# A change to a kernel

A Trainium2 kernel in raw Bass for eight cores. Each change is traced through the code before it is run; then its result is given, and at the end why.

## The reference

~~~python
import jax, jax.numpy as jnp
from jax import lax
import numpy as np
D_MODEL = 1024
BATCH = 32
SEQ = 2048
DEPTH = 2
HEAD_DIM = 64
N_Q_HEADS = 16
N_KV_HEADS = 4
GQA_GROUP = N_Q_HEADS // N_KV_HEADS
ATTN_WIDTH = N_Q_HEADS * HEAD_DIM
KV_WIDTH = N_KV_HEADS * HEAD_DIM
WINDOW = 128
BLOCK = WINDOW
CONV_WIDTH = D_MODEL
CONV_K = 3
D_FF = 4 * D_MODEL
RMS_EPS = 1e-6
NEG_INF = -1e30
IN_SPLIT_SIZES = (ATTN_WIDTH, KV_WIDTH, KV_WIDTH, CONV_WIDTH, CONV_WIDTH, CONV_WIDTH, D_MODEL, D_MODEL)
IN_COLS = sum(IN_SPLIT_SIZES)
kernel_name = "hybrid_swa_sink_alibi_shortconv_gated_block"
def rmsnorm(x, g):
    xf = x.astype(jnp.float32)
    y = xf * lax.rsqrt(jnp.mean(xf * xf, axis=-1, keepdims=True) + RMS_EPS)
    return (y * g.astype(jnp.float32)).astype(x.dtype)
def alibi_slopes():
    h = np.arange(1, N_Q_HEADS + 1, dtype=np.float32)
    return jnp.asarray(np.power(np.float32(2.0), -8.0 * h / N_Q_HEADS), dtype=jnp.float32)
def sliding_window_sink_attention(q, k, v, sinks):
    B, S = q.shape[0], q.shape[1]
    nblk = S // BLOCK
    qb = q.reshape(B, nblk, BLOCK, N_KV_HEADS, GQA_GROUP, HEAD_DIM)
    kb = k.reshape(B, nblk, BLOCK, N_KV_HEADS, HEAD_DIM)
    vb = v.reshape(B, nblk, BLOCK, N_KV_HEADS, HEAD_DIM)
    pad = ((0, 0), (1, 0), (0, 0), (0, 0), (0, 0))
    k_band = jnp.concatenate([jnp.pad(kb[:, :-1], pad), kb], axis=2)
    v_band = jnp.concatenate([jnp.pad(vb[:, :-1], pad), vb], axis=2)
    qb = jnp.moveaxis(qb, 1, 0)
    k_band = jnp.moveaxis(k_band, 1, 0)
    v_band = jnp.moveaxis(v_band, 1, 0)
    r = jnp.arange(BLOCK)[:, None]
    j = jnp.arange(2 * BLOCK)[None, :]
    dist = BLOCK + r - j
    in_window = (dist >= 0) & (dist < WINDOW)
    slopes = alibi_slopes().reshape(N_KV_HEADS, GQA_GROUP)
    bias = -slopes[:, :, None, None] * dist.astype(jnp.float32)[None, None]
    sink = sinks.astype(jnp.float32).reshape(1, N_KV_HEADS, GQA_GROUP, 1, 1)
    scale = HEAD_DIM ** -0.5
    def one_block(args):
        qi, ki, vi, i = args
        s = jnp.einsum('bqhgd,bkhd->bhgqk', qi, ki, preferred_element_type=jnp.float32) * scale + bias
        valid = in_window & ((i - 1) * BLOCK + j >= 0)
        s = jnp.where(valid, s, NEG_INF)
        m = jnp.maximum(jnp.max(s, axis=-1, keepdims=True), sink)
        p = jnp.exp(s - m)
        denom = jnp.sum(p, axis=-1, keepdims=True) + jnp.exp(sink - m)
        return jnp.einsum('bhgqk,bkhd->bqhgd', (p / denom).astype(vi.dtype), vi)
    out = lax.map(one_block, (qb, k_band, v_band, jnp.arange(nblk)))
    return jnp.moveaxis(out, 0, 1).reshape(B, S, ATTN_WIDTH)
def gated_short_conv(b_gate, c_gate, u, conv_w, conv_b):
    y = c_gate * u
    z = lax.conv_general_dilated(
        y, conv_w[:, None, :], window_strides=(1,), padding=[(CONV_K - 1, 0)],
        dimension_numbers=('NWC', 'WIO', 'NWC'), feature_group_count=CONV_WIDTH)
    return b_gate * (z + conv_b)
def setup_inputs(seed: int = 0) -> dict:
    key = jax.random.key(seed)
    ks = jax.random.split(key, 18)
    f32 = jnp.float32
    nrm = lambda k, shape, s: jax.random.normal(k, shape, f32) * s
    return {
        "x": nrm(ks[0], (BATCH, SEQ, D_MODEL), 1.0),
        "g_mix": 1.0 + nrm(ks[1], (DEPTH, D_MODEL), 0.02),
        "w_in": nrm(ks[2], (DEPTH, D_MODEL, IN_COLS), D_MODEL ** -0.5),
        "b_gates": nrm(ks[3], (DEPTH, 2 * D_MODEL), 0.02),
        "sinks": nrm(ks[4], (DEPTH, N_Q_HEADS), 1.0),
        "w_attn_out": nrm(ks[5], (DEPTH, ATTN_WIDTH, D_MODEL), ATTN_WIDTH ** -0.5),
        "conv_w": nrm(ks[6], (DEPTH, CONV_K, CONV_WIDTH), CONV_K ** -0.5),
        "conv_b": nrm(ks[7], (DEPTH, CONV_WIDTH), 0.02),
        "w_conv_out": nrm(ks[8], (DEPTH, CONV_WIDTH, D_MODEL), CONV_WIDTH ** -0.5),
        "w_o": nrm(ks[9], (DEPTH, D_MODEL, D_MODEL), D_MODEL ** -0.5),
        "g_mlp": 1.0 + nrm(ks[10], (DEPTH, D_MODEL), 0.02),
        "w_up": nrm(ks[11], (DEPTH, D_MODEL, D_FF), D_MODEL ** -0.5),
        "w_down": nrm(ks[12], (DEPTH, D_FF, D_MODEL), D_FF ** -0.5),
        "g_final": 1.0 + nrm(ks[13], (D_MODEL,), 0.02),
    }
def reference(x, g_mix, w_in, b_gates, sinks, w_attn_out, conv_w, conv_b, w_conv_out, w_o,
              g_mlp, w_up, w_down, g_final):
    B, S, _ = x.shape
    split_idx = list(np.cumsum(IN_SPLIT_SIZES)[:-1])
    for l in range(DEPTH):
        h = rmsnorm(x, g_mix[l])
        proj = jnp.einsum('bsd,dc->bsc', h, w_in[l])
        q, k, v, cb, cc, cu, ga, gc = jnp.split(proj, split_idx, axis=-1)
        q = q.reshape(B, S, N_Q_HEADS, HEAD_DIM)
        k = k.reshape(B, S, N_KV_HEADS, HEAD_DIM)
        v = v.reshape(B, S, N_KV_HEADS, HEAD_DIM)
        y_attn = jnp.einsum('bse,ed->bsd', sliding_window_sink_attention(q, k, v, sinks[l]), w_attn_out[l])
        y_conv = jnp.einsum('bse,ed->bsd', gated_short_conv(cb, cc, cu, conv_w[l], conv_b[l]), w_conv_out[l])
        gate_a = jax.nn.sigmoid(ga + b_gates[l, :D_MODEL])
        gate_c = jax.nn.sigmoid(gc + b_gates[l, D_MODEL:])
        merged = gate_a * y_attn + gate_c * y_conv
        x = x + jnp.einsum('bsd,de->bse', merged, w_o[l])
        h2 = rmsnorm(x, g_mlp[l])
        u = jnp.square(jax.nn.relu(jnp.einsum('bsd,df->bsf', h2, w_up[l])))
        x = x + jnp.einsum('bsf,fd->bsd', u, w_down[l])
    return rmsnorm(x, g_final)
~~~

## The kernel

This version passes the check below.

~~~python
import numpy as np
import ml_dtypes
import concourse.bass as bass
import concourse.mybir as mybir
from concourse.bass_utils import run_bass_kernel_spmd
F32 = mybir.dt.float32
BF16 = mybir.dt.bfloat16
AF = mybir.ActivationFunctionType
ALU = mybir.AluOpType
D = 1024
KC = 8
T = 512
NBLK = 4
L_FULL = 2
SEQ = 2048
N_CORES = 8
NQH = 16
HD = 64
EPS = 1e-6
NWSLOT = 5
NPSB = 8
SPASS = (1, 2, 0, 1, 2)
XP = 4
WP = 4
TDMA = 3
OQ, OK_, OV, OCB, OCC, OCU, OGA, OGC = 0, 1024, 1280, 1536, 2560, 3584, 4608, 5632
HE = [0, 1, 2, 3, 8, 9, 10, 11]
HO = [4, 5, 6, 7, 12, 13, 14, 15]
def _win_perm():
    cols = []
    for c in range(8):
        cols += list(range(OQ + HE[c] * 64, OQ + HE[c] * 64 + 64))
        cols += list(range(OQ + HO[c] * 64, OQ + HO[c] * 64 + 64))
    cols += list(range(OK_, OK_ + 256))
    cols += list(range(OV, OV + 256))
    for i in range(8):
        cols += list(range(OCC + 128 * i, OCC + 128 * i + 128))
        cols += list(range(OCU + 128 * i, OCU + 128 * i + 128))
        cols += list(range(OCB + 128 * i, OCB + 128 * i + 128))
        cols += list(range(OGC + 128 * i, OGC + 128 * i + 128))
    cols += list(range(OGA, OGA + 1024))
    return np.asarray(cols, dtype=np.int64)
MQ, MKV, MC, MGA = 0, 1024, 1536, 5632
def _tile_catalogue():
    t = [("win", 0, MQ, 512), ("win", 0, MQ + 512, 512), ("win", 0, MKV, 512)]
    t += [("win", 0, MC + 512 * i, 512) for i in range(8)]
    t += [("wco", 0, 512 * jg, 512) for jg in range(2)]
    for jg in range(2):
        t += [("win", 0, MGA + 512 * jg, 512), ("wao", 0, 512 * jg, 512)]
    t += [("wo", 0, 512 * og, 512) for og in range(2)]
    t += [("wup", 0, 512 * fg, 512) for fg in range(8)]
    t += [("wdn", 1024 * kq, 512 * og, 512) for og in range(2) for kq in range(4)]
    return t
T512 = _tile_catalogue()
TIDX = {k: i for i, k in enumerate(T512)}
class Prog:
    ENG = ["pe", "act", "dve", "pool", "sp"]
    def __init__(self):
        self.q = {e: [] for e in self.ENG}
        self.cnt = {}
        self.seen = {e: {} for e in self.ENG}
        self.lastw = {}
        self.readers = {}
    def op(self, eng, fn, reads=(), writes=(), inc=True, dma=None):
        deps = {}
        def add(t):
            if t is None:
                return
            s, v = t
            if v > deps.get(s, 0):
                deps[s] = v
        for r in reads:
            add(self.lastw.get(r))
        for w in writes:
            add(self.lastw.get(w))
            rd = self.readers.get(w)
            if rd:
                for s, v in rd.items():
                    add((s, v))
        waits = []
        seen = self.seen[eng]
        for s, v in deps.items():
            if s == "pe" and eng == "pe":
                continue
            if v > seen.get(s, 0):
                waits.append((s, v))
                seen[s] = v
        if dma is not None:
            self.cnt[dma] = self.cnt.get(dma, 0) + 16
            tok = (dma, self.cnt[dma])
            incspec = (dma, 16)
        elif inc:
            self.cnt[eng] = self.cnt.get(eng, 0) + 1
            tok = (eng, self.cnt[eng])
            incspec = (eng, 1)
        else:
            tok = (eng, self.cnt.get(eng, 0) + 1)
            incspec = None
        self.q[eng].append((waits, fn, incspec))
        for r in reads:
            rd = self.readers.setdefault(r, {})
            if tok[1] > rd.get(tok[0], 0):
                rd[tok[0]] = tok[1]
        for w in writes:
            self.lastw[w] = tok
            self.readers[w] = {}
        return tok
    def final_wait(self, eng, toks):
        waits = []
        for s, v in toks:
            if v > self.seen[eng].get(s, 0):
                waits.append((s, v))
                self.seen[eng][s] = v
        self.q[eng].append((waits, None, None))
    def sem_keys(self):
        return list(self.cnt.keys())
def build_program(ntiles, depth, tiles_per_seq=4, dbg=None):
    nc = bass.Bass("TRN2", target_bir_lowering=False)
    L = depth
    dt = nc.dram_tensor
    N512 = len(T512)
    x_d = dt("x", [ntiles, 128, KC * T], F32, kind="ExternalInput").ap()
    out_d = dt("out", [ntiles, 128, KC * T], F32, kind="ExternalOutput").ap()
    w512_d = dt("w512", [L, N512, 128, KC * 512], F32, kind="ExternalInput").ap()
    NPV = L * 64 + 8
    pvec_d = dt("pvec", [128, NPV], F32, kind="ExternalInput").ap()
    sink_d = dt("sinkb", [128, L * 16], F32, kind="ExternalInput").ap()
    etab_d = dt("etab", [128, 2 * 16 * 128], F32, kind="ExternalInput").ap()
    idb_d = dt("identb", [128, 128], BF16, kind="ExternalInput").ap()
    scr512 = dt("wscr512", [L, N512, 128, KC * 512], BF16, kind="Internal").ap()
    sb = nc.alloc_sbuf_tensor
    big = sb("big", [128, 32, T], BF16)
    xT = sb("xT", [128, 2, KC, T], F32)
    hb = sb("hb", [128, KC, T], BF16)
    mbuf = sb("mbuf", [128, KC, T], F32)
    kT = sb("kT", [128, L, 2, 5 * 128], BF16)
    Vt = sb("Vt", [128, L, 5, 4 * 65], BF16)
    etab = sb("etab_s", [128, 2, 16, 128], F32)
    PT = sb("PT", [128, 4, 1024], BF16)
    sexp = sb("sexp", [128, 4, T], F32)
    ccs = sb("ccs", [128, T], F32)
    yb = sb("yb", [128, 2, T + 2], F32)
    zb = sb("zb", [128, 2, T], F32)
    yh = sb("yh", [128, L, 8, 2], F32)
    attn_n = sb("attn_n", [128, 3, D], BF16)
    den = sb("den", [128, 2, 8], F32)
    rden = sb("rden", [128, 2, 8], F32)
    wk = sb("wk", [128, 5, T], F32)
    ssb = sb("ssb", [128, T], BF16)
    mse = sb("mse", [128, T], F32)
    rst = sb("rst", [128, 3, T], F32)
    wbuf = sb("wbuf", [128, NWSLOT, KC, 512], BF16)
    pvec = sb("pvec_s", [128, NPV], F32)
    hbias = sb("hbias", [128, L, 16], F32)
    sexpk = sb("sinkexp", [128, L * 16], F32)
    epsc = sb("epsc", [128, 1], F32)
    identb = sb("identb_s", [128, 128], BF16)
    ones = sb("ones", [128, 128], BF16)
    psf = nc.alloc_psum_tensor("psf", [128, NPSB, 512], F32)
    P = Prog()
    P.sbuf_left = nc.sbuf_bytes_remaining
    def col(name, l, c):
        base = {"g_mix": 0, "g_mlp": 8, "b_ga": 16, "b_gc": 24, "cw0": 32, "cw1": 40, "cw2": 48, "cb": 56}[name]
        o = l * 64 + base + c
        return pvec[:, o:o + 1]
    def gfin(c):
        o = L * 64 + c
        return pvec[:, o:o + 1]
    PV_, SK_, ET_, ID_, ON_, EP_, HBI_ = [("c", i) for i in range(7)]
    def emit_xload(t, pieces=XP, after=()):
        b = t % 2
        n = KC // pieces
        for p in range(pieces):
            P.op("sp", lambda e, t=t, b=b, p=p, n=n: e.dma_start(
                out=xT[:, b, p * n:(p + 1) * n, :].rearrange("q a n -> q (a n)"),
                in_=x_d[t, :, p * n * T:(p + 1) * n * T]),
                reads=after, writes=[("xT", b, p * n + i) for i in range(n)], dma=("xl", b, p))
    P.op("sp", lambda e: e.dma_start(out=pvec[:], in_=pvec_d), writes=[PV_], dma=("cst", 0))
    emit_xload(0, KC)
    X0 = [("xT", 0, KC - 1)]
    P.op("sp", lambda e: e.dma_start(out=sexpk[:], in_=sink_d), reads=X0, writes=[SK_], dma=("cst", 1))
    P.op("sp", lambda e: e.dma_start(out=identb[:], in_=idb_d), reads=X0, writes=[ID_], dma=("cst", 2))
    P.op("sp", lambda e: e.dma_start(out=etab[:].rearrange("p a h q -> p (a h q)"), in_=etab_d), reads=X0, writes=[ET_], dma=("cst", 3))
    P.q["sp"][-1][0].append((("w", 1), 16))
    P.op("dve", lambda e: e.memset(ones[:], 1.0), writes=[ON_])
    P.op("dve", lambda e: e.memset(epsc[:], EPS), writes=[EP_])
    P.op("dve", lambda e: e.memset(Vt[:], 1.0), writes=[("V", l, s) for l in range(L) for s in range(5)])
    for l in range(L):
        P.op("dve", lambda e, l=l: e.tensor_scalar(hbias[:, l, :], pvec[:, l * 64 + 16:l * 64 + 32], 0.5, None, ALU.mult),
             reads=[PV_], writes=[HBI_])
    wtiles = []
    sp_at = []
    cur = {"t": 0}
    def wget(kind, l, r0, c0, ncol):
        i = len(wtiles)
        slot = i % NWSLOT
        res = ("w", slot)
        rd = dict(P.readers.get(res, {}))
        wtiles.append(((kind, l, r0, c0, ncol), slot, rd, cur["t"]))
        fill = i // NWSLOT + 1
        P.lastw[res] = (res, 16 * fill)
        P.readers[res] = {}
        P.cnt[res] = 16 * fill
        if i == 0:
            for p in range(WP - 1):
                P.lastw[("wf", p)] = (("wf", p), 16)
                P.cnt[("wf", p)] = 16
        sp_at.append(len(P.q["sp"]))
        return slot
    def emit_weight_dmas():
        seen = P.seen["pool"]
        q = P.q["pool"]
        st_cnt = {}
        stored = {}
        stores = []
        def need(s, v, waits):
            if v > seen.get(s, 0):
                waits.append((s, v))
                seen[s] = v
        nth = {}
        for i, ((kind, l, r0, c0, ncol), slot, rd, t_) in enumerate(wtiles):
            idx = TIDX[(kind, r0, c0, ncol)]
            scr = scr512[l, idx]
            srcf = w512_d[l, idx]
            key = (l, idx)
            if key not in nth:
                nth[key] = len(nth)
            fill = i // NWSLOT + 1
            waits = []
            for s, v in rd.items():
                need(s, v, waits)
            if i in (1, 2):
                need(("xl", 0, KC // 2 * i - 1), 16, waits)
            if st_cnt.get(slot, 0):
                need(("ws", slot), st_cnt[slot], waits)
            dst = wbuf[:, slot, :, 0:ncol]
            if key in stored:
                need(stored[key][0], stored[key][1], waits)
                s_ = scr.rearrange("p (kc n) -> p kc n", kc=KC)
            else:
                s_ = srcf.rearrange("p (kc n) -> p kc n", kc=KC)
            np_ = WP if i == 0 else 1
            n_ = KC // np_
            for p in range(np_):
                q.append((waits if p == 0 else [], (lambda e, dst=dst, s_=s_, p=p, n_=n_: e.dma_start(
                    out=dst[:, p * n_:(p + 1) * n_, :], in_=s_[:, p * n_:(p + 1) * n_, :])),
                    (("w", slot) if p == np_ - 1 else ("wf", p), 16)))
            if key not in stored and t_ == (1 if nth[key] < 10 else SPASS[nth[key] % len(SPASS)]):
                st_cnt[slot] = st_cnt.get(slot, 0) + 16
                P.cnt[("ws", slot)] = st_cnt[slot]
                stored[key] = (("ws", slot), st_cnt[slot])
                d_ = scr.rearrange("p (kc n) -> p kc n", kc=KC)
                stores.append((sp_at[max(i - 1, 0)], ([(("w", slot), 16 * fill)], (lambda e, dst=dst, d_=d_: e.dma_start(
                    out=d_, in_=dst)), (("ws", slot), 16))))
        for at, item in reversed(stores):
            P.q["sp"].insert(at, item)
    psstate = {"n": 0, "ring": list(range(NPSB))}
    def psget():
        r = psstate["ring"]
        b = r[psstate["n"] % len(r)]
        psstate["n"] += 1
        return b
    rr = {}
    def ring(name, n):
        v = rr.get(name, 0)
        rr[name] = v + 1
        return v % n
    def mm(b, lhsT, rhs, start, stop, reads, inc):
        P.op("pe", lambda e: e.matmul(psf[:, b, :], lhsT, rhs, start=start, stop=stop),
             reads=reads, writes=[("ps", b)], inc=inc)
    def mm_group(b, slot, c0, src):
        for kc in range(KC):
            ap, res = src(kc)
            mm(b, wbuf[:, slot, kc, c0:c0 + 128], ap, kc == 0, kc == KC - 1, [("w", slot), res], kc == KC - 1)
    def mm_outer(bs, slot, src):
        for kc in range(KC):
            ap, res = src(kc)
            p = kc * WP // KC
            wres = ("wf", p) if len(wtiles) == 1 and p < WP - 1 else ("w", slot)
            for c, b in enumerate(bs):
                mm(b, wbuf[:, slot, kc, c * 128:(c + 1) * 128], ap, kc == 0, kc == KC - 1,
                   [wres, res], kc == KC - 1)
    def bigc(i):
        return big[:, i, :]
    H0, Q0, CV0, AT0 = 0, 8, 16, 24
    def s_hb(kc):
        return hb[:, kc, :], ("hb", kc)
    def s_h0(kc):
        return bigc(H0 + kc), ("big", H0 + kc)
    def s_cv(kc):
        return bigc(CV0 + kc), ("big", CV0 + kc)
    def s_at(kc):
        return bigc(AT0 + kc), ("big", AT0 + kc)
    def stat_chunk(xb, kc):
        acc = sexp[:, 0, :]
        if kc == 0:
            P.op("act", lambda e: e.activation(acc, xT[:, xb, kc, :], AF.Square),
                 reads=[("xT", xb, kc)], writes=[("sx", 0)])
            return
        s = 1 + ring("sq", 3)
        P.op("act", lambda e: e.activation(sexp[:, s, :], xT[:, xb, kc, :], AF.Square),
             reads=[("xT", xb, kc)], writes=[("sx", s)])
        if kc == KC - 1:
            P.op("dve", lambda e: e.tensor_tensor(ssb[:], acc, sexp[:, s, :], ALU.add),
                 reads=[("sx", 0), ("sx", s)], writes=[("ssb",)])
        else:
            P.op("dve", lambda e: e.tensor_tensor(acc, acc, sexp[:, s, :], ALU.add),
                 reads=[("sx", 0), ("sx", s)], writes=[("sx", 0)])
    def stat_mm():
        b = psget()
        mm(b, ones[:], ssb[:], True, True, [ON_, ("ssb",)], True)
        return b
    def stat_fin(b, r, power):
        P.op("act", lambda e: e.activation(mse[:], psf[:, b, :], AF.Ln, bias=epsc[:, 0:1], scale=1.0 / D),
             reads=[("ps", b), EP_], writes=[("mse",)])
        P.op("act", lambda e: e.activation(rst[:, r, :], mse[:], AF.Exp, scale=power),
             reads=[("mse",)], writes=[("rst", r)])
    R1, R2, RF = 0, 1, 2
    def norm_chunk(dst, dres, xb, kc, g, r):
        P.op("dve", lambda e: e.scalar_tensor_tensor(dst, xT[:, xb, kc, :], g, rst[:, r, :], ALU.mult, ALU.mult),
             reads=[("xT", xb, kc), ("rst", r), PV_], writes=[dres])
    def h_ahead(xb, kc):
        norm_chunk(hb[:, kc, :], ("hb", kc), xb, kc, col("g_mix", 0, kc), R1)
    def emit_final(t, pieces):
        xb = t % 2
        for kc in range(KC):
            norm_chunk(xT[:, xb, kc, :], ("xT", xb, kc), xb, kc, gfin(kc), RF)
            if (kc + 1) % (KC // pieces) == 0:
                n = KC // pieces
                k0 = kc + 1 - n
                P.op("sp", lambda e, k0=k0, n=n: e.dma_start(
                    out=out_d[t, :, k0 * T:(k0 + n) * T],
                    in_=xT[:, xb, k0:k0 + n, :].rearrange("q a n -> q (a n)")),
                    reads=[("xT", xb, k0 + i) for i in range(n)], dma=("xo", xb, kc))
    fin = []
    for kc in range(KC):
        P.op("dve", lambda e, kc=kc: e.tensor_scalar(hb[:, kc, :], xT[:, 0, kc, :], col("g_mix", 0, kc), None, ALU.mult),
             reads=[("xT", 0, kc), PV_], writes=[("hb", kc)])
        stat_chunk(0, kc)
    def emit_layer(t, l):
        xb = t % 2
        first = (t % tiles_per_seq == 0)
        last_of_seq = (t % tiles_per_seq == tiles_per_seq - 1)
        late = l > 0 or t == 0
        s_h = s_h0 if late else s_hb
        psstate["ring"] = list(range(NPSB))
        def q_evict(b, c):
            if not late:
                P.op("act", lambda e: e.activation(bigc(Q0 + c), psf[:, b, :], AF.Copy, scale=0.125),
                     reads=[("ps", b)], writes=[("big", Q0 + c)])
            else:
                P.op("dve", lambda e: e.scalar_tensor_tensor(bigc(Q0 + c), psf[:, b, :], 0.125, rst[:, R1, :], ALU.mult, ALU.mult),
                     reads=[("ps", b), ("rst", R1)], writes=[("big", Q0 + c)])
        def h_mix(kc):
            norm_chunk(bigc(H0 + kc), ("big", H0 + kc), xb, kc, col("g_mix", l, kc), R1)
        slot = wget("win", l, 0, MQ, 512)
        bs = [psget() for _ in range(4)]
        mm_outer(bs, slot, s_hb)
        if late:
            stat_fin(stat_mm(), R1, -0.5)
            h_mix(0)
            h_mix(1)
        for c in range(4):
            q_evict(bs[c], c)
        if late:
            for kc in range(2, KC):
                h_mix(kc)
        slot = wget("win", l, 0, MQ + 512, 512)
        for c in range(4):
            b = psget()
            mm_group(b, slot, c * 128, s_hb)
            if fin and c == 0:
                stat_fin(stat_mm(), RF, -0.5)
            q_evict(b, 4 + c)
        slot = wget("win", l, 0, MKV, 512)
        for cc_ in range(2):
            b = psget()
            mm_group(b, slot, cc_ * 128, s_hb)
            if late:
                P.op("dve", lambda e, b=b, cc_=cc_: e.tensor_tensor(kT[:, l, cc_, 128:640], psf[:, b, :], rst[:, R1, :], ALU.mult),
                     reads=[("ps", b), ("rst", R1)], writes=[("kT", l, 1 + s_) for s_ in range(4)])
            else:
                P.op("act", lambda e, b=b, cc_=cc_: e.activation(kT[:, l, cc_, 128:640], psf[:, b, :], AF.Copy),
                     reads=[("ps", b)], writes=[("kT", l, 1 + s_) for s_ in range(4)])
        for blk in range(NBLK):
            b = psget()
            for kc in range(KC):
                ap, res = s_h(kc)
                P.op("pe", lambda e, b=b, slot=slot, kc=kc, blk=blk, ap=ap: e.matmul(
                    psf[:, b, 0:256], ap[:, blk * 128:(blk + 1) * 128], wbuf[:, slot, kc, 256:512],
                    start=(kc == 0), stop=(kc == KC - 1)),
                    reads=[("w", slot), res], writes=[("ps", b)], inc=(kc == KC - 1))
            P.op("act", lambda e, b=b, blk=blk: e.activation(
                Vt[:, l, 1 + blk, :].rearrange("p (g d) -> p g d", g=4)[:, :, 0:64],
                psf[:, b, 0:256].rearrange("p (g d) -> p g d", g=4), AF.Copy),
                reads=[("ps", b)], writes=[("V", l, 1 + blk)])
        if fin:
            emit_final(fin.pop(0), XP)
        if t == 0 and l == 0:
            P.op("act", lambda e: e.activation(sexpk[:], sexpk[:], AF.Exp), reads=[SK_], writes=[SK_])
        emit_mix(t, l, s_h, first, last_of_seq)
        psstate["ring"] = list(range(NPSB))
        gq = []
        def ga(j, sg):
            bg = psget()
            mm_group(bg, sg, (j % 4) * 128, s_h)
            gs = ring("gate", 3)
            P.op("act", lambda e: e.activation(wk[:, gs, :], psf[:, bg, :], AF.Tanh, bias=hbias[:, l, j:j + 1], scale=0.5),
                 reads=[("ps", bg), HBI_], writes=[("wk", gs)])
            gq.append(gs)
        def ya(j, sw):
            by = psget()
            mm_group(by, sw, (j % 4) * 128, s_at)
            gs = gq.pop(0)
            ts = 3 + ring("tmpb", 2)
            P.op("dve", lambda e: e.scalar_tensor_tensor(wk[:, ts, :], wk[:, gs, :], 1.0, psf[:, by, :], ALU.add, ALU.mult),
                 reads=[("ps", by), ("wk", gs)], writes=[("wk", ts)])
            P.op("dve", lambda e: e.tensor_tensor(bigc(CV0 + j), wk[:, ts, :], mbuf[:, j, :], ALU.add),
                 reads=[("wk", ts), ("m", j)], writes=[("big", CV0 + j)])
        sgs, sws = {}, {}
        seq = [("g", 0), ("g", 1), ("g", 2)]
        for j in range(8):
            seq.append(("y", j))
            if j + 3 < 8:
                seq.append(("g", j + 3))
        for kind, j in seq:
            if kind == "g":
                if j // 4 not in sgs:
                    sgs[j // 4] = wget("win", l, 0, MGA + 512 * (j // 4), 512)
                ga(j, sgs[j // 4])
            else:
                if j // 4 not in sws:
                    sws[j // 4] = wget("wao", l, 0, 512 * (j // 4), 512)
                ya(j, sws[j // 4])
        def wo_evict(b, j):
            P.op("dve", lambda e: e.scalar_tensor_tensor(xT[:, xb, j, :], psf[:, b, :], 0.5, xT[:, xb, j, :], ALU.mult, ALU.add),
                 reads=[("ps", b), ("xT", xb, j)], writes=[("xT", xb, j)])
            P.op("act", lambda e: e.activation(hb[:, j, :], xT[:, xb, j, :], AF.Copy, scale=col("g_mlp", l, j)),
                 reads=[("xT", xb, j), PV_], writes=[("hb", j)])
        slot = wget("wo", l, 0, 0, 512)
        bs = [psget() for _ in range(4)]
        mm_outer(bs, slot, s_cv)
        for j in range(4):
            wo_evict(bs[j], j)
        slot = wget("wo", l, 0, 512, 512)
        for j in range(4, 8):
            b = psget()
            mm_group(b, slot, (j - 4) * 128, s_cv)
            wo_evict(b, j)
            stat_chunk(xb, j - 4)
        def up_evict(b, f):
            rs = ring("relu", 3)
            P.op("act", lambda e: e.activation(wk[:, rs, :], psf[:, b, :], AF.Relu),
                 reads=[("ps", b)], writes=[("wk", rs)])
            P.op("dve", lambda e: e.tensor_tensor(bigc(f), wk[:, rs, :], wk[:, rs, :], ALU.mult),
                 reads=[("wk", rs)], writes=[("big", f)])
        for fg in range(8):
            slot = wget("wup", l, 0, 512 * fg, 512)
            if fg == 0:
                bs = [psget() for _ in range(4)]
                mm_outer(bs, slot, s_hb)
                for ff in range(4):
                    up_evict(bs[ff], ff)
                continue
            for ff in range(4):
                b = psget()
                mm_group(b, slot, ff * 128, s_hb)
                up_evict(b, 4 * fg + ff)
                if fg == 1:
                    stat_chunk(xb, 4 + ff)
            if fg == 2:
                stat_fin(stat_mm(), R2, -1.0)
        ahead = l == L - 1 and t + 1 < ntiles
        if ahead:
            nxb = (t + 1) % 2
        for og in range(2):
            bs = [psget() for _ in range(4)]
            for kq in range(4):
                slot = wget("wdn", l, 1024 * kq, 512 * og, 512)
                for jj in range(4):
                    for kc in range(KC):
                        f = kq * 8 + kc
                        mm(bs[jj], wbuf[:, slot, kc, jj * 128:(jj + 1) * 128], bigc(f), f == 0, f == 31,
                           [("w", slot), ("big", f)], kc == KC - 1)
                if og == 0 and ahead:
                    if kq == 0:
                        for kc in range(KC):
                            stat_chunk(nxb, kc)
                    if kq == 1:
                        stat_fin(stat_mm(), R1, -0.5)
            if og == 0 and ahead:
                for kc in range(KC):
                    h_ahead(nxb, kc)
            for jj in range(4):
                j = 4 * og + jj
                ts = 3 + ring("tmpb", 2)
                P.op("dve", lambda e, b=bs[jj], ts=ts: e.tensor_tensor(wk[:, ts, :], psf[:, b, :], rst[:, R2, :], ALU.mult),
                     reads=[("ps", bs[jj]), ("rst", R2)], writes=[("wk", ts)])
                P.op("dve", lambda e, ts=ts, j=j: e.tensor_tensor(xT[:, xb, j, :], wk[:, ts, :], xT[:, xb, j, :], ALU.add),
                     reads=[("wk", ts), ("xT", xb, j)], writes=[("xT", xb, j)])
                if l + 1 < L:
                    P.op("act", lambda e, j=j: e.activation(hb[:, j, :], xT[:, xb, j, :], AF.Copy, scale=col("g_mix", l + 1, j)),
                         reads=[("xT", xb, j), PV_], writes=[("hb", j)])
            for j in range(4 * og, 4 * og + 4):
                stat_chunk(xb, j)
    def emit_mix(t, l, s_h, first, last_of_seq):
        psstate["ring"] = [4, 5, 6, 7]
        fill = []
        cv = {"prev": None}
        def emit_cb():
            slot_, i_, s_ = cv["prev"]
            bcb = psget()
            mm_group(bcb, slot_, 256, s_h)
            P.op("dve", lambda e: e.tensor_tensor(bigc(CV0 + i_), psf[:, bcb, :], zb[:, s_, :], ALU.mult),
                 reads=[("ps", bcb), ("z", s_)], writes=[("big", CV0 + i_)])
        cslot = {}
        def conv_c(i):
            cslot[i] = wget("win", l, 0, MC + 512 * i, 512)
            bcc = psget()
            mm_group(bcc, cslot[i], 0, s_h)
            P.op("act", lambda e: e.activation(ccs[:], psf[:, bcc, :], AF.Copy),
                 reads=[("ps", bcc)], writes=[("ccs",)])
        def conv_u(i):
            bcu = psget()
            mm_group(bcu, cslot[i], 128, s_h)
            s = ring("conv", 2)
            if first:
                P.op("dve", lambda e: e.memset(yb[:, s, 0:2], 0.0), writes=[("ybh", s)])
            else:
                P.op("dve", lambda e: e.tensor_copy(yb[:, s, 0:2], yh[:, l, i, :]),
                     reads=[("yh", l, i)], writes=[("ybh", s)])
            P.op("dve", lambda e: e.tensor_tensor(yb[:, s, 2:T + 2], psf[:, bcu, :], ccs[:], ALU.mult),
                 reads=[("ps", bcu), ("ccs",)], writes=[("yb", s)])
            P.op("act", lambda e: e.activation(zb[:, s, :], yb[:, s, 2:T + 2], AF.Identity, bias=col("cb", l, i), scale=col("cw2", l, i)),
                 reads=[("yb", s), PV_], writes=[("z", s)])
            P.op("dve", lambda e: e.scalar_tensor_tensor(zb[:, s, :], yb[:, s, 1:T + 1], col("cw1", l, i), zb[:, s, :], ALU.mult, ALU.add),
                 reads=[("yb", s), ("ybh", s), ("z", s)], writes=[("z", s)])
            P.op("dve", lambda e: e.scalar_tensor_tensor(zb[:, s, :], yb[:, s, 0:T], col("cw0", l, i), zb[:, s, :], ALU.mult, ALU.add),
                 reads=[("yb", s), ("ybh", s), ("z", s)], writes=[("z", s)])
            if not last_of_seq:
                P.op("dve", lambda e: e.tensor_copy(yh[:, l, i, :], yb[:, s, T:T + 2]),
                     reads=[("yb", s)], writes=[("yh", l, i)])
            cv["prev"] = (cslot[i], i, s)
        def gc(j):
            bg = psget()
            mm_group(bg, cslot[j], 384, s_h)
            P.op("act", lambda e: e.activation(mbuf[:, j, :], psf[:, bg, :], AF.Tanh, bias=hbias[:, l, 8 + j:9 + j], scale=0.5),
                 reads=[("ps", bg), HBI_], writes=[("m", j)])
        sws = {}
        def yc(j):
            if j // 4 not in sws:
                sws[j // 4] = wget("wco", l, 0, 512 * (j // 4), 512)
            by = psget()
            mm_group(by, sws[j // 4], (j % 4) * 128, s_cv)
            P.op("dve", lambda e: e.scalar_tensor_tensor(mbuf[:, j, :], mbuf[:, j, :], 1.0, psf[:, by, :], ALU.add, ALU.mult),
                 reads=[("ps", by), ("m", j)], writes=[("m", j)])
        for i in range(8):
            fill.append(lambda i=i: conv_c(i))
            if i > 0:
                fill.append(emit_cb)
            fill.append(lambda i=i: conv_u(i))
            if i < 6:
                fill.append(lambda i=i: gc(i))
        fill.append(emit_cb)
        fill.append(lambda: gc(6))
        fill.append(lambda: gc(7))
        for j in range(8):
            fill.append(lambda j=j: yc(j))
        def F(n):
            for _ in range(n):
                if fill:
                    fill.pop(0)()
        def emit_scores(blk, gp, st):
            kbs = [1] if (first and blk == 0) else [0, 1]
            for kb in kbs:
                slot_k = blk + kb
                for p in range(2):
                    b = 2 * kb + p
                    P.op("pe", lambda e, p=p, b=b, slot_k=slot_k: e.matmul(
                        psf[:, b, :].rearrange("p (a q) -> p a q", a=4),
                        kT[p * 64:(p + 1) * 64, l, gp, slot_k * 128:(slot_k + 1) * 128],
                        big[p * 64:(p + 1) * 64, Q0 + 4 * gp:Q0 + 4 * gp + 4, blk * 128:(blk + 1) * 128],
                        start=True, stop=True),
                        reads=[("kT", l, slot_k)] + [("big", Q0 + 4 * gp + a) for a in range(4)],
                        writes=[("ps", b)], inc=True)
            for kb in kbs:
                sx = [("sx", 2 * kb), ("sx", 2 * kb + 1)]
                P.op("act", lambda e, kb=kb: e.activation(sexp[:, 2 * kb:2 * kb + 2, :], psf[:, 2 * kb:2 * kb + 2, :], AF.Exp),
                     reads=[("ps", 2 * kb), ("ps", 2 * kb + 1)], writes=sx)
                P.op("dve", lambda e, kb=kb: e.tensor_tensor(
                    PT[:, 2 * st + kb, :],
                    sexp[:, 2 * kb:2 * kb + 2, :].rearrange("p a n -> p (a n)"),
                    etab[:, kb, 8 * gp:8 * gp + 8, :].rearrange("p a n -> p (a n)"), ALU.mult),
                    reads=sx + [ET_], writes=[("PT", 2 * st + kb)])
            return blk, gp, st, kbs
        by_dma = t >= TDMA
        ablk = [ring("an", 3) for _ in range(NBLK)]
        def emit_pv(unit):
            blk, gp, st, kbs = unit
            an = ablk[blk]
            for p in range(2):
                g = 2 * gp + p
                for a in range(4):
                    for ki, kb in enumerate(kbs):
                        P.op("pe", lambda e, a=a, kb=kb, ki=ki, p=p, g=g: e.matmul(
                            psf[:, p, a * 65:(a + 1) * 65], PT[:, 2 * st + kb, p * 512 + a * 128:p * 512 + (a + 1) * 128],
                            Vt[:, l, blk + kb, g * 65:(g + 1) * 65], start=(ki == 0), stop=(ki == len(kbs) - 1)),
                            reads=[("PT", 2 * st + kb), ("V", l, blk + kb)], writes=[("ps", p)],
                            inc=(a == 3 and ki == len(kbs) - 1))
            ds = ring("den", 2)
            pv = psf[:, 0:2, 0:260].rearrange("p b (a d) -> p b a d", a=4)
            bk = [("ps", 0), ("ps", 1)]
            P.op("dve", lambda e: e.tensor_tensor(
                den[:, ds, :].rearrange("p (b a) -> p b a", b=2), pv[:, :, :, 64],
                sexpk[:, l * 16 + 8 * gp:l * 16 + 8 * gp + 8].rearrange("p (b a) -> p b a", b=2), ALU.add),
                reads=bk + [SK_], writes=[("den", ds)])
            P.op("dve", lambda e: e.reciprocal(rden[:, ds, :], den[:, ds, :]),
                 reads=[("den", ds)], writes=[("rden", ds)])
            P.op("dve", lambda e: e.tensor_tensor(
                attn_n[:, an, gp * 512:(gp + 1) * 512].rearrange("p (b a d) -> p b a d", b=2, a=4),
                pv[:, :, :, 0:64],
                rden[:, ds, :].rearrange("p (b a) -> p b a", b=2).unsqueeze(3).broadcast_to([128, 2, 4, 64]), ALU.mult),
                reads=bk + [("rden", ds)], writes=[("attn_n", an, 2 * gp), ("attn_n", an, 2 * gp + 1)])
        def emit_tr(blk):
            an = ablk[blk]
            if by_dma:
                P.op("sp", lambda e: e.dma_start_transpose(
                    out=big[:, AT0:AT0 + 8, blk * 128:(blk + 1) * 128], in_=attn_n[:, an, :]),
                    reads=[("attn_n", an, g) for g in range(4)], writes=[("big", AT0 + j) for j in range(8)], dma=("tr", blk))
                return
            b = 2
            pst = psf[:, b, :].bitcast(BF16)
            for j in range(8):
                P.op("pe", lambda e, j=j: e.transpose(pst[:, j * 128:(j + 1) * 128], attn_n[:, an, j * 128:(j + 1) * 128], identb[:]),
                     reads=[("attn_n", an, j // 2), ID_], writes=[("ps", b)], inc=(j == 7))
            P.op("act", lambda e: e.activation(
                big[:, AT0:AT0 + 8, blk * 128:(blk + 1) * 128], pst.rearrange("p (a q) -> p a q", a=8), AF.Copy),
                reads=[("ps", b)], writes=[("big", AT0 + j) for j in range(8)])
        units = [(blk, gp) for blk in range(NBLK) for gp in range(2)]
        pend = None
        tr = []
        for n, (blk, gp) in enumerate(units):
            u = emit_scores(blk, gp, n % 2)
            F(1 if by_dma and n > 3 else 2)
            if tr:
                emit_tr(tr.pop(0))
            if pend is not None:
                emit_pv(pend)
                if pend[1] == 1 and by_dma:
                    emit_tr(pend[0])
                elif pend[1] == 1:
                    tr.append(pend[0])
            F(3 if by_dma or n < 7 else 1)
            pend = u
        emit_pv(pend)
        if by_dma:
            emit_tr(pend[0])
        while fill:
            F(1)
        if not by_dma:
            emit_tr(pend[0])
        if not last_of_seq:
            P.op("dve", lambda e: e.tensor_copy(kT[:, l, :, 0:128], kT[:, l, :, 512:640]),
                 reads=[("kT", l, 4)], writes=[("kT", l, 0)])
            P.op("dve", lambda e: e.tensor_copy(Vt[:, l, 0, :], Vt[:, l, 4, :]),
                 reads=[("V", l, 4)], writes=[("V", l, 0)])
    for t in range(ntiles):
        cur["t"] = t
        for l in range(L):
            emit_layer(t, l)
            if l == 0 and t + 1 < ntiles:
                emit_xload(t + 1, after=[("big", H0)] if t == 0 else ())
        fin.append(t)
    psstate["ring"] = list(range(NPSB))
    stat_fin(stat_mm(), RF, -0.5)
    emit_final(fin.pop(0), KC)
    emit_weight_dmas()
    P.final_wait("sp", [(k, v) for k, v in P.cnt.items() if isinstance(k, tuple) and k[0] == "xo"])
    sems = {}
    for k in P.sem_keys():
        nm = "s_" + ("_".join(str(z) for z in k) if isinstance(k, tuple) else str(k))
        sems[k] = nc.alloc_semaphore(nm)
    def runner(name):
        def body(e):
            for waits, fn, inc in P.q[name]:
                for s, v in waits:
                    e.wait_ge(sems[s], v)
                if fn is None:
                    continue
                ins = fn(e)
                if inc is not None:
                    ins.then_inc(sems[inc[0]], inc[1])
        return body
    with nc.Block() as block:
        block.tensor(runner("pe"))
        block.scalar(runner("act"))
        block.vector(runner("dve"))
        block.gpsimd(runner("pool"))
        block.sync(runner("sp"))
    return nc, P
def host_consts(depth):
    slopes = np.power(np.float32(2.0), -8.0 * np.arange(1, NQH + 1, dtype=np.float32) / NQH).astype(np.float32)
    j = np.arange(128)[:, None]
    r = np.arange(128)[None, :]
    et = np.zeros((128, 2, NQH, 128), dtype=np.float32)
    for h in range(NQH):
        dprev = (128 + r - j).astype(np.float32)
        dcur = (r - j).astype(np.float32)
        et[:, 0, h, :] = np.where(j > r, np.exp(-slopes[h] * np.maximum(dprev, 0.0)), 0.0)
        et[:, 1, h, :] = np.where(j <= r, np.exp(-slopes[h] * np.maximum(dcur, 0.0)), 0.0)
    identb = np.eye(128, dtype=np.float32).astype(ml_dtypes.bfloat16)
    return et.reshape(128, -1), identb
def prep_weights(inputs, depth):
    L = depth
    perm = _win_perm()
    ws = {
        "win": np.asarray(inputs["w_in"], dtype=np.float32)[:L][:, :, perm],
        "wao": np.asarray(inputs["w_attn_out"], dtype=np.float32),
        "wco": np.asarray(inputs["w_conv_out"], dtype=np.float32),
        "wo": np.asarray(inputs["w_o"], dtype=np.float32),
        "wup": np.asarray(inputs["w_up"], dtype=np.float32),
        "wdn": np.asarray(inputs["w_down"], dtype=np.float32),
    }
    def tiled(tiles):
        out = np.empty((L, len(tiles), 128, KC * tiles[0][3]), dtype=np.float32)
        for l in range(L):
            for i, (kind, r0, c0, n) in enumerate(tiles):
                blk = ws[kind][l, r0:r0 + 1024, c0:c0 + n]
                out[l, i] = blk.reshape(KC, 128, n).transpose(1, 0, 2).reshape(128, KC * n)
        return out
    def cols(v):
        return np.asarray(v, dtype=np.float32).reshape(8, 128).T
    pv = np.zeros((128, L * 64 + 8), dtype=np.float32)
    for l in range(L):
        o = l * 64
        pv[:, o + 0:o + 8] = cols(inputs["g_mix"][l])
        pv[:, o + 8:o + 16] = cols(inputs["g_mlp"][l])
        pv[:, o + 16:o + 24] = cols(np.asarray(inputs["b_gates"])[l, :D])
        pv[:, o + 24:o + 32] = cols(np.asarray(inputs["b_gates"])[l, D:])
        pv[:, o + 32:o + 40] = cols(np.asarray(inputs["conv_w"])[l, 0])
        pv[:, o + 40:o + 48] = cols(np.asarray(inputs["conv_w"])[l, 1])
        pv[:, o + 48:o + 56] = cols(np.asarray(inputs["conv_w"])[l, 2])
        pv[:, o + 56:o + 64] = cols(inputs["conv_b"][l])
    pv[:, L * 64:L * 64 + 8] = cols(inputs["g_final"])
    sinkb = np.ascontiguousarray(np.broadcast_to(np.asarray(inputs["sinks"], dtype=np.float32)[:L].reshape(1, L * 16), (128, L * 16)))
    et, identb = host_consts(L)
    shared = {
        "w512": tiled(T512),
        "pvec": pv, "sinkb": sinkb, "etab": et, "identb": identb,
    }
    return shared
_CACHE = {}
def run(inputs, depth=L_FULL, seq=SEQ, dbg=None):
    x = np.asarray(inputs["x"], dtype=np.float32)
    B, S, _ = x.shape
    assert S == seq and B % N_CORES == 0
    bpc = B // N_CORES
    tiles_per_seq = S // T
    ntiles = bpc * tiles_per_seq
    key = (ntiles, depth, tiles_per_seq, dbg)
    if key not in _CACHE:
        _CACHE[key] = build_program(ntiles, depth, tiles_per_seq, dbg)[0]
    nc = _CACHE[key]
    shared = prep_weights(inputs, depth)
    in_maps = []
    for c in range(N_CORES):
        m = dict(shared)
        xc = x[c * bpc:(c + 1) * bpc].reshape(ntiles, T, KC, 128)
        m["x"] = np.ascontiguousarray(xc.transpose(0, 3, 2, 1)).reshape(ntiles, 128, KC * T)
        in_maps.append(m)
    res = run_bass_kernel_spmd(nc, in_maps, core_ids=list(range(N_CORES)))
    outs = [np.asarray(r["out"], dtype=np.float32).reshape(ntiles, 128, KC, T).transpose(0, 3, 2, 1).reshape(bpc, S, D)
            for r in res.results]
    return np.concatenate(outs, axis=0)
def kernel(**inputs):
    return run(inputs)
~~~

## The check

Each version is built for the chip and then run in the instruction-level simulator with its race detector on. The run must end, and the outputs must be finite and agree with the reference within bounds. A version can fail by a data race, a semaphore race, a deadlock, NaN or inf, wrong values, a read of memory that it has not written, or a refusal by the build. The simulator fills memory that was never written with NaN and refuses most reads of bytes that still belong to an earlier tile.

## Change 1, to the kernel above

~~~diff
--- before.py
+++ after.py
@@ -19,7 +19,7 @@
 EPS = 1e-6
 NWSLOT = 5
 NPSB = 8
-SPASS = (1, 2, 0, 1, 2)
+SPASS = (1, 2, 3, 2, 0, 3, 2, 1, 3, 2)
 XP = 4
 WP = 4
 TDMA = 3
@@ -125,7 +125,7 @@
     NPV = L * 64 + 8
     pvec_d = dt("pvec", [128, NPV], F32, kind="ExternalInput").ap()
     sink_d = dt("sinkb", [128, L * 16], F32, kind="ExternalInput").ap()
-    etab_d = dt("etab", [128, 2 * 16 * 128], F32, kind="ExternalInput").ap()
+    dist_d = dt("dist", [128, 2 * 128], F32, kind="ExternalInput").ap()
     idb_d = dt("identb", [128, 128], BF16, kind="ExternalInput").ap()
     scr512 = dt("wscr512", [L, N512, 128, KC * 512], BF16, kind="Internal").ap()
     sb = nc.alloc_sbuf_tensor
@@ -180,8 +180,7 @@
     X0 = [("xT", 0, KC - 1)]
     P.op("sp", lambda e: e.dma_start(out=sexpk[:], in_=sink_d), reads=X0, writes=[SK_], dma=("cst", 1))
     P.op("sp", lambda e: e.dma_start(out=identb[:], in_=idb_d), reads=X0, writes=[ID_], dma=("cst", 2))
-    P.op("sp", lambda e: e.dma_start(out=etab[:].rearrange("p a h q -> p (a h q)"), in_=etab_d), reads=X0, writes=[ET_], dma=("cst", 3))
-    P.q["sp"][-1][0].append((("w", 1), 16))
+    P.op("sp", lambda e: e.dma_start(out=ccs[:, 0:256], in_=dist_d), reads=X0, writes=[("ccs",)], dma=("cst", 3))
     P.op("dve", lambda e: e.memset(ones[:], 1.0), writes=[ON_])
     P.op("dve", lambda e: e.memset(epsc[:], EPS), writes=[EP_])
     P.op("dve", lambda e: e.memset(Vt[:], 1.0), writes=[("V", l, s) for l in range(L) for s in range(5)])
@@ -360,6 +359,11 @@
             stat_fin(stat_mm(), R1, -0.5)
             h_mix(0)
             h_mix(1)
+        if t == 0 and l == 0:
+            for h in range(NQH):
+                P.op("act", lambda e, h=h: e.activation(etab[:, :, h, :], ccs[:, 0:256].rearrange("p (b r) -> p b r", b=2), AF.Exp,
+                                                        scale=-(2.0 ** (-8.0 * (h + 1) / NQH))),
+                     reads=[("ccs",)], writes=[ET_])
         for c in range(4):
             q_evict(bs[c], c)
         if late:
@@ -699,17 +703,11 @@
         block.sync(runner("sp"))
     return nc, P
 def host_consts(depth):
-    slopes = np.power(np.float32(2.0), -8.0 * np.arange(1, NQH + 1, dtype=np.float32) / NQH).astype(np.float32)
     j = np.arange(128)[:, None]
     r = np.arange(128)[None, :]
-    et = np.zeros((128, 2, NQH, 128), dtype=np.float32)
-    for h in range(NQH):
-        dprev = (128 + r - j).astype(np.float32)
-        dcur = (r - j).astype(np.float32)
-        et[:, 0, h, :] = np.where(j > r, np.exp(-slopes[h] * np.maximum(dprev, 0.0)), 0.0)
-        et[:, 1, h, :] = np.where(j <= r, np.exp(-slopes[h] * np.maximum(dcur, 0.0)), 0.0)
+    d = np.concatenate([np.where(j > r, 128 + r - j, 30000), np.where(j <= r, r - j, 30000)], axis=1).astype(np.float32)
     identb = np.eye(128, dtype=np.float32).astype(ml_dtypes.bfloat16)
-    return et.reshape(128, -1), identb
+    return d, identb
 def prep_weights(inputs, depth):
     L = depth
     perm = _win_perm()
@@ -743,10 +741,10 @@
         pv[:, o + 56:o + 64] = cols(inputs["conv_b"][l])
     pv[:, L * 64:L * 64 + 8] = cols(inputs["g_final"])
     sinkb = np.ascontiguousarray(np.broadcast_to(np.asarray(inputs["sinks"], dtype=np.float32)[:L].reshape(1, L * 16), (128, L * 16)))
-    et, identb = host_consts(L)
+    d, identb = host_consts(L)
     shared = {
         "w512": tiled(T512),
-        "pvec": pv, "sinkb": sinkb, "etab": et, "identb": identb,
+        "pvec": pv, "sinkb": sinkb, "dist": d, "identb": identb,
     }
     return shared
 _CACHE = {}
~~~

### Trace

1. Hunks in order.
 - `SPASS` grows from 5 to 10 entries and now holds the value 3. It picks the pass in which each bf16 weight tile is stored to `wscr512`, so it touches the `("ws", slot)` semaphores and SP queue positions.
 - The DRAM input `etab` becomes `dist`, [128, 256] F32.
 - The SP load of `etab` goes, along with its hand-added wait on `("w", 1)` at 16. A load of `dist` into `ccs[:, 0:256]` under `("ccs",)` and semaphore `("cst", 3)` takes its place.
 - Sixteen ACT Exp ops are added at t=0, l=0 between `h_mix(1)` and `q_evict`. They read `ccs` and write `etab` under `ET_`.
 - The host returns distances with 30000 as the mask value, and the map key becomes `dist`.

2. Store passes. Each layer takes 3+8+2+4+2+8+8 = 35 tiles, so one t takes 70 and 70 keys exist. Keys 0..9 store at t=1. For the rest `nth % 10` picks: key 10 at 1, 11 at 2, 12 at 3, 13 at 2, 14 at 0, 15 at 3, 69 at 2. With `run`'s 16 tiles, all of these t exist. A key visited before its store still loads from `w512_d`, so no load reads unwritten scratch. Key 12, for example, loads F32 at t=0..3, stores at t=3, and at t=4 waits on `stored[key]`. If a shorter run were built, an unreached pass would only mean F32 loads throughout.

3. Do the `("ws", slot)` counts stay ordered? The tile index is 70t + nth and 70 % 5 = 0, so slot = nth % 5. Each fill of a slot waits on `st_cnt[slot]` before it overwrites. A store waits on `("w", slot)` at `16 * fill`, and the next fill of that slot cannot start until the store has landed. So two stores of one slot are never in flight together, and neither are two fills. Waits are for full multiples of 16, as the Trainium skill's DMA page requires. No early pass is possible.

4. The value 3 meets `TDMA = 3`: stores now share the SP queue with `dma_start_transpose` for the first time. Could a store on SP block a transpose that the store's own fill needs? The store of tile i sits at `sp_at[i-1]` and waits for fill i. Fill i waits for the readers of tile i-5. A cycle needs such a reader to be emitted after `wget(i-1)` and to hang on a later SP item.

5. Positions in a layer: 0, 1 are q, 2 is kv, 3..10 are conv, 11, 12 are wco, 13 is ga0, 14 is wao0, 15 is ga1, 16 is wao1, 17, 18 are wo, 19..26 are up, 27..34 are down. The last readers:
 - Tile 2 ends before wget 3, and its slot's next fill is 7.
 - Conv tile 3 ends with the `emit_cb` run after wget 4, next fill 8, store position wget 7.
 - Conv tiles 9 and 10 end with `gc(6)` and `gc(7)` before wget 11, next fills 14 and 15.
 - Tile 13 ends at g3 before wget 15, next fill 18.
 - Tile 14 ends at y3 before wget 16, next fill 19.
 - Tile 15 ends at g7 before wget 17, next fill 20, store position wget 19.
 - Tile 30 ends before wget 31, next fill is tile 0 of the following layer, store position tile 34.
 
 In every case the readers of i-5 are emitted before `wget(i-1)`. Earlier Pool fills need only still earlier readers and stores.

6. An indirect path: the `attn_n` ring of 3 makes DVE's blk 3 write wait for the transpose of blk 0, and PE then waits for DVE through the PSUM banks. A PE reader emitted before `wget(i-1)` can depend only on transposes emitted before it, and those stand ahead of the store on SP. The same holds for `emit_xload` and `emit_final`. Everything that fill i waits for was emitted before `wget(i-1)`, so the suspected cycle does not form.

7. Insertion: `reversed(stores)` with nondecreasing `sp_at` keeps each earlier index valid. The first `sp_at` is past the constant loads, so the `dist` load stays ahead of every store.

8. Transposes beside plain stores: the Trainium skill's DMA page says a transpose next to ordinary DMAs needs nothing. Only SP transposes here, so there is one transposing stream. Stores read `wbuf` and write `scr512`; transposes read `attn_n` and write `big`. The bytes are disjoint.

9. The removed wait on `("w", 1)` at 16 was never put into `seen`, so no later wait was dropped on its strength. It only delayed the `etab` transfer. Tiles 1 and 2 keep their own Pool waits on `("xl", 0, 3)` and `("xl", 0, 7)`. Nothing loses its order.

10. `dist` into `ccs`: the DMA writes [128, 256] F32 of a [128, 512] buffer, matching the DRAM shape. It waits for `("xl", 0, 7)`. The first ACT Exp reads `("ccs",)` and so waits for `("cst", 3)` at 16. All eight x pieces precede it on SP and need no compute, so no hang arises.

11. `ccs` reuse: the next writer is `conv_c(0)` on ACT. Its deps are the 16 ACT read tokens and the DMA token, which ACT has already awaited; the last ACT token is emitted as a wait on ACT's own semaphore, met when that Exp completes. It then writes all 512 columns before DVE reads them. No stale half remains in use.

12. The new ACT op: output `etab[:, :, h, :]` is [128, 2, 128] with partitions from dim 0, input is `ccs` viewed as (b r) with b=2. Both are SBUF F32, and the scale is an immediate. This fits func(scale * in). Head h=0 writes columns h*128.. in both halves, h=7 and h=15 likewise, so 2*16*128 elements are covered.

13. Does DVE see all of `etab`? Each Exp writes `ET_`, leaving the token of h=15. The multiply in `emit_scores` reads `ET_` and waits for that ACT count, which covers the earlier fifteen. PE and DVE between `h_mix(1)` and the scores wait for nothing after these Exps that ACT could be blocked on. `ET_` has no writer any more except these ops.

14. Values: the slope for index h is 2^(-8(h+1)/16), as before. Prev block: `j > r` gives 128+r-j in 1..127. Current: `j <= r` gives r-j in 0..127. Masked entries give exp(-slope*30000). The mildest slope, 2^-8, gives exp(-117), below the smallest fp32 subnormal, thus 0. The steepest gives exp(-21213), also 0. Distance 0 gives 1. No positive argument occurs, so no inf; the LUT error in Exp is tiny against bf16 `PT`.

15. Host names: `host_consts` returns a [128, 256] float32 array, and `"dist": d` matches the declared input. No user of `etab_d` is left.

16. The riskiest new access is the t=3 store waiting on SP in front of DMA transposes. It is closed by `sp_at[max(i - 1, 0)]` together with all readers of tile i-5 preceding that point. The `ccs` sharing is closed by the `("ccs",)` tokens. No fault was found, so the forecast is a pass.

Verdict before the run: it passes the check (chance of passing: 93 in 100).

### Result

The version passed the check. It also gave the right result on a Trainium2 chip.

## Why change 1 passed

A near version gave wrong values:

~~~text
output 0 (32, 2048, 1024): relative error 5.475e-01 (under 2e-2 is asked for); farthest at (22, 479, 925): 1.2664140462875366 for -2.510692596435547
~~~

From that version to this one:

~~~diff
--- before.py
+++ after.py
@@ -358,4 +358,6 @@
         if late:
             stat_fin(stat_mm(), R1, -0.5)
+            h_mix(0)
+            h_mix(1)
         if t == 0 and l == 0:
             for h in range(NQH):
@@ -363,6 +365,4 @@
                                                         scale=-(2.0 ** (-8.0 * (h + 1) / NQH))),
                      reads=[("ccs",)], writes=[ET_])
-            h_mix(0)
-            h_mix(1)
         for c in range(4):
             q_evict(bs[c], c)
~~~

The easiest place to break was the spot in `emit_layer` where the sixteen `etab` Exps were inserted. When `late` is true, `s_h` is `s_h0`, so the V, conv and gate matmuls read `big` chunks 0 to 7. `late` holds for every l=1 as well as for t=0. In this version `h_mix(0)` and `h_mix(1)` stand under `if late:`, and only the Exps are under `if t == 0 and l == 0:`.

The near version has those two calls under the narrower test. At l=1 only `range(2, KC)` is normalised, and chunks 0 and 1 still hold layer 0's squared ReLU values from `up_evict`. They were written and their readers are ordered, so neither a race nor NaN results. The run reports finite wrong values, relative error 5.475e-01. These two calls are the only difference between the versions, which pins the cause. The deciding rule comes from the code: every chunk that `s_h0` reads must be rewritten for each late layer.

The other new parts hold by their tokens. The Exps wait for `("cst", 3)`, the DVE multiply waits on `ET_`, and `conv_c(0)` waits for the last Exp's read of `ccs`. The masked distance 30000 underflows to 0 even at slope 2^-8. The run on the chip agrees.

The trace in hindsight. Steps 10 to 14 decide the table's correctness, and steps 4 to 6 the new store order. Step 1 records the insertion "between `h_mix(1)` and `q_evict`", but no step checks that both calls stay under `if late:`, the place where the near version breaks.

Step 11 is false in "Its deps are the 16 ACT read tokens and the DMA token". `readers` keeps one highest value per semaphore, so there is one ACT token, the sixteenth Exp's, plus the DMA token. The wait it then describes is right.

The result settles the doubts about SP stores ahead of transposes and about Exp accuracy for the build that was run. The shorter run in step 2 was not run.

To carry over. When one-time setup is inserted among calls guarded by a wider condition, check for each later layer and tile that every chunk its readers use is still written under the wider condition.
